# A change to a kernel

A Trainium2 kernel in raw Bass. Each change is traced through the code before it is run; then its result is given, and at the end why.

## The inputs

From the reference program:

~~~python
D_MODEL = 1024
BATCH = 1
SEQ = 256
DEPTH = 2
HEAD_DIM = 64
D_MIX = D_MODEL
POOL_WIDTH = D_MIX // 4
POOL_WINDOWS = (2, 4, 8, 16)
POOL_GROUP = POOL_WIDTH // len(POOL_WINDOWS)
MOBA_WIDTH = D_MIX // 4
MOBA_HEADS = MOBA_WIDTH // HEAD_DIM
MOBA_BLOCK = 256
MOBA_TOPK = 3
MOBA_QCHUNK = 32
DIL_WIDTH = D_MIX // 4
DIL_HEADS = DIL_WIDTH // HEAD_DIM
DILATIONS = ((128, 1), (512, 4), (2048, 16))
CONV_WIDTH = D_MIX - POOL_WIDTH - MOBA_WIDTH - DIL_WIDTH
CONV_KERNEL = 31
ROPE_THETA = 500000.0
ROPE_DIMS = HEAD_DIM // 4
D_FF = 2816
RMS_EPS = 1e-6
LN_EPS = 1e-5
NEG_INF = -1e30
OFF_POOL = 0
OFF_MOBA = OFF_POOL + POOL_WIDTH
OFF_DIL = OFF_MOBA + 3 * MOBA_WIDTH
OFF_CONV = OFF_DIL + 3 * DIL_WIDTH
D_IN = OFF_CONV + 2 * CONV_WIDTH
GRID_W = 64
CTX_LEN = 256
EPS = 1e-6
NEG_INF_2 = -1e30
MIX_WIDTH = D_MODEL
A_GROUPS = 4
A_CHUNK = 128
A_WIDTH = MIX_WIDTH // 2
A_GDIM = A_WIDTH // A_GROUPS
B_HEADS = 8
B_WIDTH = MIX_WIDTH - A_WIDTH
B_HDIM = B_WIDTH // B_HEADS
def setup_inputs(seed=0):
    out = dict(first_inputs(seed))
    for name, value in second_inputs(seed + 1).items():
        if name != "x":
            out[name + "_2"] = value
    return out
def setup_inputs(seed=0):
    import zlib
    import numpy as np
    out = dict(_drawn_inputs(seed))
    spreads = {}
    factors = {'conv_b': 6.396,
     'conv_ln_b': 8.0,
     'a_b_s_2': 3.235,
     'a_v_g_2': 5.624,
     'b_rpb_2': 6.343,
     'c_q_g_2': 8.0,
     'c_k_g_2': 8.0,
     'conv_b_2': 5.417}
    for name, (base, spread) in spreads.items():
        noise = np.random.default_rng([zlib.crc32(name.encode()), seed]).standard_normal(out[name].shape)
        drawn = base * np.exp(spread * noise) if base else spread * noise
        out[name] = __import__('jax').numpy.asarray(drawn.astype(out[name].dtype))
    for name, factor in factors.items():
        out[name] = (out[name] * factor).astype(out[name].dtype)
    return out
~~~

## The kernel

This version passes the check below. Parts that the changes do not touch are left out, as marked.

~~~python
from contextlib import ExitStack
import numpy as np
import concourse.bass as bass
from concourse import mybir
F = mybir.dt.float32
R = mybir.dt.float32r
I32 = mybir.dt.int32
ACT = mybir.ActivationFunctionType
ALU = mybir.AluOpType
AX = mybir.AxisListType.X
MUL, ADD, SUB = ALU.mult, ALU.add, ALU.subtract
DEPTH = 2
# ... lines 13 to 22 left out
    at, out = 0, {}
# ... lines 24 to 29 left out
        self.sem, self.step, self.count, self.at, self.known = sem, step, 0, {}, False
    def tick(self, key):
        self.count += self.step
        self.also(key)
        return self.sem, self.step
# ... lines 35 to 50 left out
def weight_order():
# ... lines 52 to 60 left out
    for l in range(DEPTH):
# ... lines 62 to 64 left out
        else:
            out += [("w_qkv", j) for j in (0, 1, 4, 2, 3, 5)]
            out += [("w_out_c", j) for j in range(4)]
# ... lines 68 to 71 left out
def program(nc, a, out):
    with ExitStack() as ctx:
        def sb(name, shape, dt=F):
            return ctx.enter_context(nc.sbuf_tensor("s_" + name, shape, dt))
        raw = sb("raw", [128, SLOTS, 2048])
        wh = sb("wh", [128, SLOTS, 2048], R)
        wl = sb("wl", [128, SLOTS, 2048], R)
        X = sb("X", [128, 2, 8, 256])
        xx = sb("xx", [128, 2, 8, 512], R)
        xh, xl = xx[:, 0, :, :], xx[:, 1, :, :]
        big = sb("big", [128, 11264])
        hh = sb("hh", [128, 2, 512], R)
        hl = sb("hl", [128, 2, 512], R)
        tmp = sb("tmp", [128, 6, 512])
        aux = sb("aux", [128, 2, 512])
        ropes = sb("ropes", [128, 2, 256])
        ca_at, ca_n = columns(C_ALL)
        c1_at, c1_n = columns(C_ONE)
        c2_at, c2_n = columns(C_TWO)
        v_at, v_n = columns(VECS)
        ca = sb("ca", [128, ca_n])
        cb = sb("cb", [128, max(c1_n, c2_n)])
        vec = sb("vec", [128, v_n])
        st = sb("st", [128, 8, 16])
# ... lines 96 to 101 stand in the diff
        ps = [ctx.enter_context(nc.psum_tensor(f"ps{i}", [128, 512], F)) for i in range(8)]
        gain_dram = nc.dram_tensor("gain_dram", [4, 16, 128], F).ap()
        signals = []
        def signal(name, step=1):
            signals.append(Signal(ctx.enter_context(nc.semaphore("s_" + name)), step))
            return signals[-1]
        vec_in, ca_in, pos_in = (signal(n, 16) for n in ("vec_in", "ca_in", "pos_in"))
        norm_in, x_in = signal("norm_in", 16), [signal(f"x_in{i}", 16) for i in range(2)]
        first_raw = [signal(f"first_raw{i}", 16) for i in range(2)]
        cb_in, ctx_in, out_done = (signal(n, 16) for n in ("cb_in", "ctx_in", "out_done"))
        raw_in = [signal(f"raw_in{i}", 16) for i in range(SLOTS)]
        ada_in = [signal(f"ada_in{i}", 16) for i in range(2)]
        bias_in = [signal(f"bias_in{i}", 16) for i in range(4)]
        gains_out, gains_copied = signal("gains_out", 16), signal("gains_copied")
        gain_in = {key: signal("gain_in_" + "".join(map(str, key)), 16) for key in
                   ("final", ("m", 0, 0), ("m", 0, 1), ("f", 0, 0), ("f", 0, 1), ("m", 1, 0))}
        product = signal("product")
        w_high, x_high, squared, rooted = (signal(n) for n in ("w_high", "x_high", "squared", "rooted"))
        gated, copied, exped, turned = (signal(n) for n in ("gated", "copied", "exped", "turned"))
        half, shifted, table = (signal(n) for n in ("half", "shifted", "table"))
        evened = signal("evened")
        w_low, x_low, summed, scaled = (signal(n) for n in ("w_low", "x_low", "summed", "scaled"))
        normed, hidden, resid, tapped = (signal(n) for n in ("normed", "hidden", "resid", "tapped"))
# ... lines 125 to 130 stand in the diff
        rows_in, rows_summed = signal("rows_in", 16), signal("rows_summed")
        multiplied, folded = signal("multiplied"), signal("folded")
        def const(name):
            i, n = ca_at[name]
            return ca[:, i:i + n]
        def one(name):
            i, n = c1_at[name]
            return cb[:, i:i + n]
# ... lines 139 to 146 left out
        def pair(ap):
            return ap.rearrange("p (a t) -> p a t", t=256)
        def both(t):
            return t.unsqueeze(1).to_broadcast([128, 2, 256])
        def T(i):
            return tmp[:, i, :]
# ... lines 153 to 156 left out
        order = weight_order()
        unit = {nj: u for u, nj in enumerate(order)}
        four = unit["ffn2_down", 11]
        place, taken_from, given_to, last, now = [], [], {}, {}, -1
        for u, (name, j) in enumerate(order):
            if u == unit["w_out_c", 3]:
                last[3] = unit["w_qkv", 5]
            p = min(range(4 if u < four and name != "w_out" or u >= unit["w_out_c", 3] else 3),
# ... lines 165 to 185 left out
        def out_both(k, lo):
            return xh[:, k, lo:lo + 256], xl[:, k, lo:lo + 256]
# ... lines 188 to 194 left out
        Ys = [by_token(big[:, 2048 * q:2048 * q + 2048]) for q in range(2)]
# ... lines 196 to 209 left out
        before = {("mix", 0): ("ffn1", 0), ("ffn2", 0): ("mix", 0), ("ffn1", 1): ("ffn2", 0), ("mix", 1): ("ffn1", 1),
                  ("ffn2", 1): ("mix", 1), ("final", 0, 0): ("ffn2", 1)}
        def gain(s, k):
            return v({"mix": "mix_norm"}.get(s[0], s[0] + "_norm"), 8 * s[1] + k)
        def ada_buf(f):
            return big[:, 5632 + 2048 * (f % 2):7680 + 2048 * (f % 2)]
        hc = big[:, 0:572].rearrange("p (c t) -> p c t", t=286)
        yc = big[:, 572:1084].rearrange("p (c t) -> p c t", t=256)
        qk = {n: big[:, 1084 + 512 * i:1596 + 512 * i] for i, n in enumerate(("qd", "kd", "qm", "km"))}
        vs = {n: big[:, 3132 + 512 * i:3644 + 512 * i].rearrange("p (a f) -> p a f", f=256)
              for i, n in enumerate(("vd", "vm"))}
        U = big[:, 9728:10272].rearrange("p (c t) -> p c t", t=272)
        W1 = big[:, 10272:10816].rearrange("p (c t) -> p c t", t=272)
        W2 = aux[:, :, :].rearrange("p a t -> p (a t)")[:, 0:544].rearrange("p (c t) -> p c t", t=272)
        cos1, sin1 = ropes[:, 0, :], ropes[:, 1, :]
        strips = big[:, 10816:11136]
        strip_c = strips[:, 22:278].rearrange("p (k n) -> p k n", k=8)
        def c_strip(k, i):
            return strips[:, 32 * k + 22 - 2 * i:32 * k + 54 - 2 * i]
        def ones_strip(v):
            return strips[:, 283 - v:315 - v]
        rows = X[:, 1, :, :]
# ... lines 232 to 237 stand in the diff
        Ke = big[:, 2048:4096].rearrange("p (c t) -> p c t", t=512)
        Ve = big[:, 4096:6144].rearrange("p (a f) -> p a f", f=512)
        Ue = big[:, 6144:8192].rearrange("p (c t) -> p c t", t=512)
        VA = big[:, 8192:10240].rearrange("p (a f) -> p a f", f=512)
        bias_at = [aux[:, 0, :], aux[:, 1, :], big[:, 10240:10752], big[:, 10752:11264]]
        Qo = big[:, 0:2048].rearrange("p (c t) -> p c t", t=256)
        Ko = big[:, 2048:3072].rearrange("p (c t) -> p c t", t=512)
        Vo = big[:, 3072:4096].rearrange("p (a f) -> p a f", f=256)
        k_places = [big[:, 10240:10752], big[:, 10752:11264], cb[:, 768:1280], cb[:, 1280:1792]]
# ... lines 247 to 340 left out
        def even_heads():
            heads = []
            for h in range(16):
                rb, c, ctx_ = 64 * (h % 2), h % 8 // 2, h // 8
                heads.append({
                    "keys": 256 if ctx_ else 512,
                    "mask": None if ctx_ else lambda q, h=h: pair(bias_at[h % 4])[:, q, :],
# ... lines 348 to 351 left out
                    "qk_in": [copied["even", "qk", 7, 1]], "v_in": [copied["even", "v", h % 8 // 4, 1]]})
            return Attention(
                "even", heads, [big[:, 8192 + 512 * i:8704 + 512 * i] for i in range(4)],
                [tmp[:, 2 * i:2 * i + 2, :].rearrange("p a t -> p (a t)") for i in range(2)],
                lambda p: out_both(4 + p % 4, 256 * (p // 4)), (0, 1, 2, 3), (4, 5), (6, 7))
        def odd_heads():
            heads = []
            for h in range(16):
                kv, rb, c = h // 4, 64 * (h % 2), h // 2
                heads.append({
                    "keys": 512, "mask": None,
                    "q": lambda q, rb=rb, c=c: Qo[rb:rb + 64, c, 128 * q:128 * q + 128],
                    "k": k_places[kv][rb:rb + 64, :],
# ... lines 365 to 371 stand in the diff
                [big[:, 8192 + 1024 * i:9216 + 1024 * i] for i in range(2)],
                lambda p: out_both(p, 0), (4, 5, 6, 7), (0, 1), (2, 3))
        def sync(sp):
            def load(*which):
                for name, j in which:
                    u = unit[name, j]
                    if u >= SLOTS:
                        sp.wait_ge(*w_low[u - SLOTS])
                    sp.dma_start(raw[:, u % SLOTS, :], a[name][j]).then_inc(*raw_in[u % SLOTS].tick(u))
            first, second = a[order[0][0]][order[0][1]], a[order[1][0]][order[1][1]]
            sp.dma_start(raw[:, 0, 0:1024], first[:, 0:1024]).then_inc(*first_raw[0].tick(0))
            sp.dma_start(X[:, 1, 0:4, :], a["x"][:, 0:4, :]).then_inc(*x_in[0].tick(0))
            sp.dma_start(X[:, 1, 4:8, :], a["x"][:, 4:8, :]).then_inc(*x_in[1].tick(0))
            sp.dma_start(raw[:, 0, 1024:2048], first[:, 1024:2048]).then_inc(*raw_in[0].tick(0))
            sp.dma_start(ca[:, :], a["c_all"]).then_inc(*ca_in.tick(0))
            sp.dma_start(raw[:, 1, 0:1024], second[:, 0:1024]).then_inc(*first_raw[1].tick(1))
            sp.dma_start(raw[:, 1, 1024:2048], second[:, 1024:2048]).then_inc(*raw_in[1].tick(1))
            load(*order[2:3])
            sp.dma_start(ropes[:, 0, :].bitcast(I32), a["pos"]).then_inc(*pos_in.tick(0))
            load(*order[3:4])
            load(*order[4:7])
            sp.dma_start(ada_buf(0), a["w_ada"][0]).then_inc(*ada_in[0].tick(0))
            load(*order[7:9])
            sp.dma_start(ada_buf(1), a["w_ada"][1]).then_inc(*ada_in[1].tick(1))
            load(*order[9:10])
            sp.dma_start(cb[:, 0:c1_n], a["c_one"]).then_inc(*cb_in.tick("one"))
            second = unit["ffn2_gate", 12] + 3
            load(*order[10:second])
            sp.wait_ge(*product[("mix", 1), "out", 3])
            sp.dma_start(cb[:, 0:c2_n], a["c_two"]).then_inc(*cb_in.tick("two"))
            sp.dma_start(X[:, 1, :, :], a["ctx"]).then_inc(*ctx_in.tick(0))
            wo = unit["w_out_ab", 0]
            load(*order[second:wo + 1])
            sp.wait_ge(*resid["pre", 0, 0, 3])
            for h in range(4):
                sp.dma_start(bias_at[h], a["bias"][h]).then_inc(*bias_in[h].tick(h))
            load(*order[wo + 1:wo + 3])
# ... lines 409 to 415 stand in the diff
            sp.wait_ge(*out_done[3])
        def tensor(pe):
            freed = {}
            def claim(b):
                if b in freed:
                    pe.wait_ge(*freed[b])
            def mm(o, lhsT, rhs, start, stop):
                return pe.matmul(o, lhsT, rhs, start=start, stop=stop, skip_group_check=True)
            def mm3(o, lh, ll, rh, rl, start, stop):
                mm(o, ll, rh, start, False)
                mm(o, lh, rl, False, False)
                return mm(o, lh, rh, False, stop)
            def idle_products(b, n, values):
                claim(b)
                for _ in range(n):
                    mm(ps[b][:, 0:256], values[:, 0:128], values, True, True)
            def x_cols(k, lo, n):
                return xh[:, k, lo:lo + n], xl[:, k, lo:lo + n]
            def w_cols(u, k, lo, n):
                return wide(wh, u)[:, k, lo:lo + n], wide(wl, u)[:, k, lo:lo + n]
            def chunks(u, banks, keys, N, x_waits=None, k_major=False, lo=0, aside={}, at=None, last=True):
                pe.wait_ge(*w_low[u])
                one_bank = len(banks) == 1
                for b in banks:
                    if at is None or at[1]:
                        claim(b)
                steps = [(k, c) for k in range(8) for c in range(2)] if k_major else \
                    [(k, c) for c in range(2) for k in range(8)]
                for n, (k, c) in enumerate(steps):
                    if n in aside:
                        aside[n]()
# ... lines 447 to 452 left out
                    m = mm3(ps[b][:, off:off + N], *w_cols(u, k, 128 * c, 128), *x_cols(k, lo, N), start, k == 7)
# ... lines 454 to 457 left out
            def halves(u, banks, key, x_waits=None, aside={}):
                pe.wait_ge(*w_low[("first half", u) if u < 2 else u])
                for b in banks:
                    claim(b)
                steps = [(k, c) for k in range(8) for c in range(2)] if x_waits or u == 1 else \
                    [(k, c) for c in range(2) for k in range(8)]
                for n, (k, c) in enumerate(steps):
# ... lines 465 to 471 left out
                    W, L = w_cols(u, k, 128 * c, 128)
# ... lines 473 to 477 left out
            def tokens(u, banks, keys, tiles, x_waits=None, together=False, aside={}, last=True, source=None):
# ... lines 479 to 484 left out
                for n, (k, i) in enumerate(steps):
# ... lines 486 to 494 left out
                    W, L = w_cols(u, k, 0, 256)
# ... lines 496 to 549 left out
            def spread(key, t, b, after):
                pe.wait_ge(*scaled[key, "diag"])
                claim(b)
                mm(ps[b][:, 0:256], const("mean256"), T(t)[:, 0:256], True, True).then_inc(*product.tick((key, "rs")))
# ... lines 554 to 580 left out
            def bound_turn(B, *ps_):
                for p in ps_:
                    b = turn_bank[B][p]
                    claim(b)
                    pe.wait_ge(*normed[norm_of(B), p // 2 * 2 + 1])
# ... lines 586 to 589 left out
                    m.then_inc(*product.tick((norm_of(B), "turn", p)))
                    freed[b] = x_low[norm_of(B), p]
            def ctx_tokens(i):
# ... lines 593 to 597 left out
                m.then_inc(*product.tick(("ctx tokens", i)))
                freed[b] = copied["ctx tokens", i]
            def turn(s, p):
                b = p
                prev = before[s]
                claim(b)
                pe.wait_ge(*resid[prev, p if prev[0] == "mix" else 2 * (p // 2) + 1])
                for t in range(2):
                    for c in range(2):
                        m = pe.transpose(ps[b][:, 256 * c + 128 * t:256 * c + 128 * t + 128],
                                         Xt[:, t, 256 * p + 128 * c:256 * p + 128 * c + 128], const("ident"))
                m.then_inc(*product.tick((s, "turn", p)))
                freed[b] = x_low[s, "x", 2 * p + 1]
# ... lines 611 to 680 left out
            def scores(H, p):
                for q in range(2):
                    for h, hd in H.pair_of(p):
# ... lines 684 to 687 left out
                        mm(H.score(h, q), hd["q"](q), hd["k"](hd["W"][q]), True, True).then_inc(
# ... lines 689 to 702 left out
            def values(H, p):
# ... lines 704 to 710 left out
                for kc in range(nkc):
                    for h, hd in H.pair_of(p):
                        lo = 128 if hd["W"][0] <= 128 * kc else 0
# ... lines 714 to 717 left out
            def unit_scores(A, u):
                for j, (q, off, n) in enumerate(A.parts(u)):
                    for i, hd in A.pair_of(u):
# ... lines 721 to 724 left out
                        mm(ps[A.bank(u, i)][:, off:off + n], hd["q"](q), hd["k"], True, True).then_inc(
# ... lines 726 to 754 left out
            def attend(A, n):
                if n < len(A.units):
                    unit_scores(A, n)
                if n >= 3:
                    unit_values(A, n - 3)
                if 2 <= n < len(A.units) + 2:
                    unit_turns(A, n - 2)
            def mixer(l):
# ... lines 763 to 765 left out
                def project(j, after, x_waits=None, aside={}):
                    b = at["in", j]
                    chunks(unit["w_in", 9 * l + j], [b], [(s, "in", j)], 256, x_waits, x_waits is not None, aside=aside)
                    freed[b] = after
                def rope(n, t):
# ... lines 771 to 773 left out
                    mm(ps[b][:, :], const("rope1"), T(t), True, True).then_inc(*product.tick((s, "rope", n)))
# ... lines 775 to 836 left out
            def out_proj(l, name, streams, x_waits, aside):
# ... lines 838 to 923 left out
            def turn_tile(t):
                B = ("m", 1, 0)
                for k in range(8):
                    if k % 2 == 0:
                        claim(4 + k // 2)
                        pe.wait_ge(*normed[norm_of(B), t + 2 * (k // 4)])
                    m = pe.transpose(turned_tile(t, k), Ys[0][:, t, 128 * k:128 * k + 128], const("ident"))
                    if k % 2:
                        m.then_inc(*product.tick((norm_of(B), "turn", t, k // 2)))
                        freed[4 + k // 2] = x_low[norm_of(B), t, k // 2]
            def out_tiles():
                B = ("m", 1, 0)
                for t in range(2):
                    for j in range(4):
                        u, bank = unit["w_out_c", j], 2 * t + j // 2
                        pe.wait_ge(*w_low[u])
                        if j % 2 == 0:
                            claim(bank)
                        for k in range(8):
# ... lines 943 to 947 left out
                            W, L = w_cols(u, k, 0, 256)
# ... lines 949 to 957 left out
            def odd():
# ... lines 959 to 970 left out
                def root(x, t, b, at):
                    pe.wait_ge(*squared["odd", x])
                    if at == 0:
                        claim(b)
                    for n in range(4):
                        m = mm(ps[b][:, at + 2 * n:at + 2 * n + 2], T(t)[:, 128 * n:128 * n + 128], const("headcols"),
                               True, True)
                    m.then_inc(*product.tick(("odd", "root", x)))
                    freed[b] = rooted["odd", x]
                def scale(x, t, b):
                    claim(b)
# ... lines 982 to 997 stand in the diff
                def step1():
                    scale("k0", 0, 5)
                    scale("k1", 1, 3)
# ... lines 1001 to 1023 stand in the diff
                out_tiles()
            C = ("pre", 0, 1)
            def gain_lines_():
                claim(4)
                pe.wait_ge(*modulated[0])
                pe.wait_ge(*modulated[1])
                for i, (l, c) in enumerate(((0, 16), (0, 40))):
                    pe.transpose(ps[4][0:16, 128 * i:128 * i + 128], mod[:, l, c:c + 8, :].rearrange("p k s -> p (k s)"),
                                 const("ident"))
                pe.transpose(ps[4][0:8, 256:384], mod[:, 1, 16:24, 0], const("ident"))
                pe.transpose(ps[4][0:8, 384:512], v("final_norm", 0, 8), const("ident")).then_inc(*product.tick("gain lines"))
# ... lines 1035 to 1041 left out
            idle_products(0, 8, big[:, 0:256])
            for l in range(DEPTH):
# ... lines 1044 to 1047 left out
                else:
                    ffn("ffn2", l, None, {2: lambda: (stat(C, 3, 5, summed[C]), gain_lines_()), 3: lambda: spread(C, 4, 6, normed[C, 3]),
# ... lines 1050 to 1058 left out
            for p in range(4):
                claim(4 + p)
                for t in range(2):
                    for c in range(2):
                        m = pe.transpose(ps[4 + p][:, 256 * c + 128 * t:256 * c + 128 * t + 128],
                                         Xs[0][:, t, 256 * p + 128 * c:256 * p + 128 * c + 128], const("ident"))
                m.then_inc(*product.tick(("out x", p)))
            for p in range(4):
                claim(p)
                pe.wait_ge(*normed["out", p // 2 * 2 + 1])
                for t in range(2):
                    for c in range(2):
                        m = pe.transpose(ps[p][:, 256 * c + 128 * t:256 * c + 128 * t + 128],
                                         Ys[0][:, t, 256 * p + 128 * c:256 * p + 128 * c + 128], const("ident"))
                m.then_inc(*product.tick(("out y", p)))
        def scalar(act):
# ... lines 1075 to 1088 left out
            def fill():
# ... lines 1090 to 1094 left out
                if f % 12 == 11:
# ... lines 1096 to 1098 left out
                    act.activation(tmp[:, 5, 0:256], ps[7][:, 256:512], ACT.Copy).then_inc(*half.tick(g))
# ... lines 1100 to 1103 left out
            def x_high_parts(s, p):
                for c in range(2):
                    act.wait_ge(*product[s, "turn", p])
# ... lines 1107 to 1163 left out
            def ffn(tag, l, aside={}, beside_down={}):
# ... lines 1165 to 1167 left out
                for j in range(11):
# ... lines 1169 to 1174 left out
                    act.wait_ge(*normed[s, "g", j])
# ... lines 1176 to 1205 left out
            def turned_out(H, p):
                for h, hd in H.pair_of(p):
                    for q in range(2):
# ... lines 1209 to 1211 left out
                        W = hd["W"][q]
# ... lines 1213 to 1228 left out
            def unit_turned(A, u):
                for i, hd in A.pair_of(u):
# ... lines 1231 to 1233 left out
                    src = ps[A.tbank[i]][:, :]
                    if A.units[u][1] is None:
                        src, dst = (src.rearrange("p (q c t) -> p q c t", q=2, t=128),
                                    A.pt(u, i).rearrange("p c (q t) -> p q c t", t=128))
                    else:
                        src, dst = src.rearrange("p (c t) -> p c t", t=128), A.pt(u, i)
                    act.activation(dst, src, ACT.Copy).then_inc(*turned.tick((A.name, u, i)))
            def attend(A, n, between=None):
                if 1 <= n <= len(A.units):
                    unit_exps(A, n - 1)
                if between:
                    between()
                if n >= 3 and A.ends(n - 3):
                    out_high(A, A.units[n - 3][0])
                if 2 <= n < len(A.units) + 2:
                    unit_turned(A, n - 2)
            def mixer(l):
# ... lines 1251 to 1255 left out
                def copy(j, n, t):
                    act.wait_ge(*product[s, "in", j])
                    act.activation(T(t), ps[at["in", j]][:, :], ACT.Copy).then_inc(*copied.tick((s, n)))
# ... lines 1259 to 1275 left out
                act.wait_ge(*roped[s, "qd"])
# ... lines 1277 to 1281 left out
                act.wait_ge(*roped[s, "kd"])
# ... lines 1283 to 1333 left out
            def spread_norm(key, s, tiles, b, mods, parts=range(4)):
                for p in parts:
                    t = T(tiles[p])
                    for n in range(2):
                        A, B = mods(2 * p + n, s)
                        act.wait_ge(*normed[key, p])
# ... lines 1340 to 1348 left out
            def ctx_squares():
# ... lines 1350 to 1355 left out
                for b in range(4):
                    if b == 3:
                        act.wait_ge(*summed[C, 1])
                    act.activation(pair(T((3, 4, 5, 4)[b])), stream(b, 1), ACT.Square).then_inc(*squared.tick((C, b)))
# ... lines 1360 to 1363 left out
            def ctx_tokens(i):
                act.wait_ge(*product["ctx tokens", 2 if i < 2 else 3])
# ... lines 1366 to 1407 left out
            def bound_high(B, mods, *ps_):
                q = B[2]
                for p in ps_:
                    for c in range(2):
                        A, S = mods(2 * p + c, q)
                        act.wait_ge(*product[norm_of(B), "turn", p])
# ... lines 1414 to 1416 left out
            def even():
# ... lines 1418 to 1429 left out
                for j in (2, 3):
                    for n in range(2):
                        act.wait_ge(*product["even", "va", j, n])
                        act.activation(VA[:, 2 * n:2 * n + 2, 256 * (j - 2):256 * (j - 2) + 256],
                                       pair(ps[{0: 4, 1: 0}[n] + j - 2][:, :]), ACT.Gelu_apprx_tanh).then_inc(
# ... lines 1435 to 1496 left out
            def conv_ffn(l, streams, aside, chain):
# ... lines 1498 to 1520 left out
                for j in range(11):
# ... lines 1522 to 1539 left out
                    if j in aside:
                        gains(aside[j], y_out[("m", 0, 1), 3])
# ... lines 1542 to 1550 left out
            def odd():
# ... lines 1552 to 1564 left out
                def square(x, t, b, ready):
                    act.wait_ge(*product[ready])
                    if x == "q3":
                        act.wait_ge(*roped["odd", "k"])
                    act.activation(T(t), ps[b][:, :], ACT.Square).then_inc(*squared.tick(("odd", x)))
                def root(x, n, at):
                    act.wait_ge(*product["odd", "root", {"k0": "k1", "q0": "q1"}.get(x, x)])
                    act.activation(hcol[:, 16 * n:16 * n + 8], ps[{"q3": 1}.get(x, 2)][:, at:at + 8], ACT.Sqrt,
                                   bias=v("eps6")).then_inc(*rooted.tick(("odd", x)))
                def copy(x, t, b, gain, key):
                    act.wait_ge(*product["odd", "scale" if x[0] == "k" else "root", {"q0": "q1"}.get(x, x)])
                    act.activation(T(t), ps[b][:, :], ACT.Copy, scale=v(gain)).then_inc(*copied.tick(key))
                square("k0", 0, 6, ("odd", "k", 0))
                square("k1", 1, 7, ("odd", "k", 1))
                root("k0", 0, 0)
                root("k1", 1, 8)
                square("q0", 2, 0, ("odd", "q", 0))
                square("q1", 3, 1, ("odd", "q", 1))
                copy("k0", 0, 6, "k_g", ("odd", "k raw", 0))
                copy("k1", 1, 7, "k_g", ("odd", "k raw", 1))
# ... lines 1585 to 1597 stand in the diff
                    act.wait_ge(*copied["odd", "k ctx", 1])
                    act.activation(k_places[kv][0:64, :], Ko[64 * (kv % 2):64 * (kv % 2) + 64, kv // 2, :],
                                   ACT.Copy).then_inc(*copied.tick(("odd", "k", kv)))
                square("q3", 0, 5, ("odd", "q", 3))
                high_after(u[3])
                copy("q2", 4, 4, "q_g", ("odd", "q", 2))
                root("q3", 2, 0)
                copy("q3", 0, 5, "q_g", ("odd", "q", 3))
                attend(H, 0)
                attend(H, 1)
                for n in range(2):
                    act.wait_ge(*product["odd", "v", n])
                    act.activation(Vo[:, 2 * n:2 * n + 2, :], pair(ps[2 + n][:, :]), ACT.Copy).then_inc(
                        *copied.tick(("odd", "v", n)))
                gains(("m", 1, 0), y_out[("f", 0, 0), 3])
                for n in range(2, len(H.units) + 3):
                    attend(H, n)
# ... lines 1615 to 1633 left out
                def tile_high(t):
                    for k in range(8):
                        A, S = pre_ffn(1)(k, 0)
                        act.wait_ge(*product[norm_of(B), "turn", t, k // 2])
# ... lines 1638 to 1644 left out
                high_after(unit["w_out_c", 0])
# ... lines 1646 to 1657 left out
            def sines(which):
                act.wait_ge(*angle["sin", which])
                act.activation(ropes[:, which, :], aux[:, 0, 256:512], ACT.Sin).then_inc(*copied.tick(("sin", which)))
# ... lines 1661 to 1694 left out
            for p in range(4):
                act.wait_ge(*product["out x", p])
                act.activation(X[:, 1, 2 * p:2 * p + 2, :], pair(ps[4 + p][:, :]), ACT.Copy).then_inc(
                    *copied.tick(("out x", p)))
        def vector(dve):
# ... lines 1700 to 1716 left out
                    dve.tensor_scalar(t[:, 128 * t_:128 * t_ + 128], const("ident"), R_[:, 2 + t_:3 + t_], 256.0, MUL,
                                      MUL).then_inc(*scaled.tick((key, "diag")))
# ... lines 1719 to 1737 left out
                    dve.tensor_scalar(T(4)[:, 128 * t:128 * t + 128], const("ident"), Rc[:, t:t + 1], 256.0, MUL,
                                      MUL).then_inc(*scaled.tick((s, "diag")))
# ... lines 1740 to 1774 left out
            def hid_low(s, n, hid, j, q):
                dve.wait_ge(*x_high[s, "h", n])
                dve.tensor_tensor(pair(hl[:, n % 2, :]), hid[:, 2 * j:2 * j + 2, 256 * q:256 * q + 256],
                                  f32(pair(hh[:, n % 2, :])), SUB).then_inc(*x_low.tick((s, "h", n)))
# ... lines 1779 to 1783 left out
            def ffn(tag, l, aside={}, beside_down={}):
                s = (tag, l)
                hid = big[:, 0:NF * 256].rearrange("p (c t) -> p c t", t=256)
                for j in range(11):
# ... lines 1788 to 1798 left out
                    dve.tensor_tensor(pair(T(j % 2)), pair(T(j % 2)), both(Rb), MUL).then_inc(*normed.tick((s, "g", j)))
# ... lines 1800 to 1803 left out
                    dve.tensor_tensor(hid[:, 2 * j:2 * j + 2, :], pair(T(j % 2)), pair(T(2 + j % 2)), MUL).then_inc(
# ... lines 1805 to 1828 left out
            def remainders(which):
                C1, C2 = 6.28125, 1015 / 2.0 ** 19
                C3 = float(np.float32(2 * np.pi - C1 - C2))
                if not which:
                    dve.wait_ge(*copied["sin", 1])
# ... lines 1834 to 1838 left out
                angles_done(dve.tensor_scalar(rr, rr, 3.1415925, -3.1415925, ALU.min, ALU.max), ("sin", which))
            def rope_pair(x, m, t, b, dst, cos, sin, t2, final):
                dve.wait_ge(*product[m])
                dve.tensor_tensor(pair(t2), pair(ps[b][:, :]), both(sin), MUL).then_inc(*roped.tick((*x, "sin")))
                dve.tensor_tensor(pair(dst), pair(t), both(cos), MUL).then_inc(*roped.tick((*x, "cos")))
                dve.wait_ge(*roped[(*x, "cos")])
                dve.tensor_tensor(dst, dst, t2, ADD).then_inc(*roped.tick(final))
            def masks(H, p):
                for h, hd in H.pair_of(p):
# ... lines 1848 to 1862 left out
                    for q in range(2):
                        c = cols(2 * h + q)
                        if hd["mask"]:
                            dve.wait_ge(*masked[H.name, h, q])
                            src = H.e(h, q, hd["W"][q])
                        else:
                            dve.wait_ge(*product[H.name, "s", h, q if H.banks2(h) else 1])
                            src = H.score(h, q)
                        dve.tensor_reduce(c[:, 0:1], src, AX, ALU.max, negate=True).then_inc(
# ... lines 1872 to 1887 left out
            def unit_maxima(A, u):
                for i, hd in A.pair_of(u):
# ... lines 1890 to 1900 left out
                    dve.tensor_reduce(A.stat(u, "max", i, 0, n), S[:, :].rearrange("p (j w) -> p j w", j=n) if n > 1 else
                                      S[:, :], AX, ALU.max, negate=True).then_inc(
# ... lines 1903 to 1921 left out
            def attend(A, n):
                if 2 <= n < len(A.units) + 2:
                    unit_divide(A, n - 2)
                if n < len(A.units):
                    unit_maxima(A, n)
                if n >= 3 and A.ends(n - 3):
                    out_low(A, A.units[n - 3][0])
            def mixer(l):
# ... lines 1930 to 1934 left out
                dve.tensor_tensor(hc[:, :, 30:286], pair(ps[at["in", 7]][:, :]), both(Rb), MUL).then_inc(
# ... lines 1936 to 1938 left out
                dve.tensor_tensor(pair(T(4)), pair(ps[at["in", 8]][:, :]), both(Rb), MUL).then_inc(*mixed.tick((s, "g")))
                dve.wait_ge(*copied["sin", 0])
                dve.tensor_tensor(cosR, cos1, Rb, MUL).then_inc(*mixed.tick((s, "cos")))
                dve.tensor_tensor(sinR, sin1, Rb, MUL).then_inc(*mixed.tick((s, "sin")))
# ... lines 1943 to 1946 left out
                dve.tensor_tensor(U[:, :, 16:272], pair(ps[at["in", 0]][:, :]), both(Rb), MUL).then_inc(
# ... lines 1948 to 1950 left out
                dve.tensor_tensor(hc[:, :, 30:286], hc[:, :, 30:286], pair(T(4)), MUL).then_inc(*mixed.tick((s, "h")))
                low_after(unit["w_in", 9 * l])
                taps = [(k, c) for k in range(31) for c in range(2)]
                def conv(n):
                    for k, c in taps[:n]:
                        wk = v("conv_w", 62 * l + 2 * k + c)
                        src = hc[:, c, k:k + 256]
# ... lines 1958 to 1967 left out
                def rope(n, t):
                    dve.wait_ge(*(roped[s, {"kd": "qd", "qm": "kd", "km": "qm"}[n]] if n != "qd" else mixed[s, "sin"]))
# ... lines 1970 to 2073 left out
            def modulation(l):
# ... lines 2075 to 2079 left out
                for n, (c, f) in enumerate(((1, 0), (2, 1), (4, 2), (5, 3))):
                    src = mod[:, l, 8 * c:8 * c + 8, :]
# ... lines 2082 to 2091 left out
            def spread_norm(key, s, tiles, b, parts=range(4)):
                for p in parts:
# ... lines 2094 to 2096 left out
                    dve.tensor_tensor(pair(T(tiles[p])), stream(p, s), both(ps[b][:, 0:256]), MUL).then_inc(
# ... lines 2098 to 2123 left out
            def bound_sum(B, n):
# ... lines 2125 to 2129 left out
                dve.tensor_reduce(bound(q, ("sum", n)), m, AX, ADD).then_inc(*summed.tick((B, n)))
# ... lines 2131 to 2143 left out
            def bound_norm(B):
# ... lines 2145 to 2147 left out
                for b in range(4):
                    dve.wait_ge(*resid[(*B, b)])
                    dve.tensor_scalar(half_of(Ys[q], b), half_of(Xs[q], b), bound(q, ("over", 1))[:, b % 2:b % 2 + 1],
                                      None, MUL).then_inc(*normed.tick((norm_of(B), b)))
# ... lines 2152 to 2170 left out
            def even():
# ... lines 2172 to 2190 left out
                for t in range(4):
                    src, c = VA[:, t, :], cols(t)
                    for j in (2, 3):
                        dve.wait_ge(*gated["even", "va", j, t // 2])
                    dve.bn_stats(c[:, 0:6], src).then_inc(*centred.tick(("even", "stats", t)))
# ... lines 2196 to 2200 left out
                    dve.tensor_scalar(src, src, c[:, 6:7], c[:, 1:2], SUB, MUL).then_inc(*centred.tick(("even", "y", t)))
                    dve.wait_ge(*centred["even", "y", t])
                    dve.tensor_tensor(src, src, two("a_v_g"), MUL).then_inc(*centred.tick(("even", t)))
# ... lines 2204 to 2248 left out
            def conv_ffn(l, streams, chain):
# ... lines 2250 to 2271 left out
                def multiply(j):
                    for c in range(ns):
                        dst = (hid[:, 2 * j + c:2 * j + c + 1, :] if ns == 2 else hid[:, 2 * j:2 * j + 2, :])
# ... lines 2275 to 2304 left out
            def odd():
# ... lines 2306 to 2319 left out
                cos2, sin2 = two("cos2"), two("sin2")
# ... lines 2321 to 2325 left out
                def root(x, t, n):
                    c = hcol[:, 16 * n:16 * n + 16]
                    dve.wait_ge(*rooted["odd", x])
                    dve.reciprocal(c[:, 8:16], c[:, 0:8]).then_inc(*scaled.tick(("odd", x, "r")))
                    dve.wait_ge(*scaled["odd", x, "r"])
                    dve.tensor_scalar(T(t).rearrange("p (n f) -> p n f", f=64),
                                      c[:, 8:16].unsqueeze(2).to_broadcast([128, 8, 64]), 0.125 if x[0] == "k" else 1.0,
                                      None, MUL).then_inc(*scaled.tick(("odd", x)))
# ... lines 2334 to 2351 stand in the diff
                root("k1", 1, 1)
                scale("k0", 0, 5, ("odd", "k raw", 0))
                scale("k1", 1, 3, ("odd", "k raw", 1))
                q_root("q0", 2)
                q_root("q1", 0)
                low_after(u[4])
                turn_k(0)
# ... lines 2359 to 2375 stand in the diff
                    attend(H, n)
                low_after(u[5])
                B = ("m", 1, 0)
                def tile_evict(t, h):
                    b = t + 2 * h
                    dve.wait_ge(*squared[B, "y", b])
                    dve.wait_ge(*gain_in[B][0])
                    dve.tensor_tensor(half_of(Ys[0], b), ps[2 * t + h][:, :], gain_rows[B][h], MUL).then_inc(
                        *y_out.tick((B, b)))
                def tile_sum(t, n):
                    dve.wait_ge(*squared[B, "yx"[n], t + 2])
                    dve.tensor_reduce(tile_bound(("sum", n), t), tile_bound("yx"[n], t), AX, ADD).then_inc(
# ... lines 2388 to 2399 left out
                def tile_norm(t):
                    tile_sum(t, 1)
                    tile_over(t, 1)
                    for b in (t, t + 2):
                        dve.wait_ge(*resid[(*B, b)])
                        dve.tensor_scalar(half_of(Ys[0], b), half_of(Xs[0], b), tile_bound(("over", 1), t), None,
                                          MUL).then_inc(*normed.tick((norm_of(B), b)))
# ... lines 2407 to 2428 left out
                low_after(unit["w_out_c", 0])
                tile_evict(1, 0)
                tile_low(0)
                tile_sum(1, 0)
                tile_evict(1, 1)
                tile_resid(1)
                tile_norm(1)
                tile_low(1)
                low_after(unit["w_out_c", 1])
# ... lines 2438 to 2443 stand in the diff
            enter(("mix", 0))
            mixer(0)
            ffn("ffn2", 0)
            enter(("ffn1", 1))
            ffn("ffn1", 1)
            enter(("mix", 1))
            mixer(1)
            ffn("ffn2", 1, {10: lambda: modulation(0)}, {0: lambda: modulation(1), 1: ctx_sums, 2: ctx_root} | {
# ... lines 2452 to 2477 left out
            for b in range(4):
                dve.wait_ge(*y_out[O, b])
                dve.tensor_scalar(half_of(Ys[0], b), half_of(Ys[0], b), bound(0, ("over", 0))[:, b % 2:b % 2 + 1], None,
                                  MUL).then_inc(*normed.tick(("out", b)))
# ... lines 2482 to 2488 left out
        def gpsimd(pool):
            pool.memset(big[:, 0:256], 0.0).then_inc(*cleared.tick("idle"))
# ... lines 2491 to 2531 left out
            for h in range(8):
# ... lines 2533 to 2536 left out
                pool.tensor_tensor(t, t, both(two("near")), ADD).then_inc(*biased.tick(h))
# ... lines 2538 to 2552 left out
def _constants():
    def swap(half, size):
        m = np.zeros((128, 128), np.float32)
        for o in range(128):
            d = o % 64
            if d < half:
                m[o + half, o] = -1.0
            elif d < size:
                m[o - half, o] = 1.0
        return m
# ... lines 2563 to 2592 left out
    return c_all.astype(np.float32), [m.astype(np.float32) for m in c_one], [m.astype(np.float32) for m in c_two]
def _layout(i):
# ... lines 2595 to 2615 left out
    const = np.broadcast_to(np.array([[1e-6, 1e-5]], np.float32), (128, 2))
# ... lines 2617 to 2624 left out
    key = np.arange(256)[None, None, :]
# ... lines 2626 to 2657 left out
~~~

## The check

Each version is built for the chip and then run in the instruction-level simulator with its race detector on. The run must end, and the outputs must be finite and agree with the reference within bounds. A version can fail by a data race, a semaphore race, a deadlock, NaN or inf, wrong values, a read of memory that it has not written, or a refusal by the build. The simulator fills memory that was never written with NaN and refuses most reads of bytes that still belong to an earlier tile. The race detector takes semaphore waits and drains, with what follows from them, as order. Queue order serves between TensorE's matmuls and transposes, except in the row-tile case below; on another engine it does not order a compute instruction's write after an earlier compute instruction's read, whatever the distance. It also counts as data races, when nothing orders them, two engines on one PSUM bank and 32-partition quadrant, reads included; two matmuls from different row tiles of one tiling mode into one bank and quadrant; and two Pool instructions in which different Q7 cores both read or both write the same 16 partitions, the cores being counted from each operand's start partition. A wait on an engine's compute instruction covers its earlier compute instructions. Most reads of SBUF or PSUM bytes last written under another tensor's name are refused, padding included.

## Change 1, to the kernel above

~~~diff
--- before.py
+++ after.py
@@ -96,6 +96,7 @@
         mod = sb("mod", [128, 2, 48, 2])
         pick = sb("pick", [128, 24])
         tiny = sb("tiny", [128, 1])
+        turn_sign = sb("turn_sign", [128, 1])
         rcol = sb("rcol", [128, 8])
         hcol = sb("hcol", [128, 48])
         bcol = sb("bcol", [128, 2, 24])
@@ -125,6 +126,8 @@
         added, picked = signal("added"), signal("picked")
         roped, masked, row_max, divided = (signal(n) for n in ("roped", "masked", "row_max", "divided"))
         raw_max = signal("raw_max")
+        k_swapped, q_swapped = signal("k_swapped", 16), [signal(f"q_swapped{j}", 16) for j in range(4)]
+        k_twice, signed = signal("k_twice", 16), signal("signed")
         modulated, angle, centred, mixed = (signal(n) for n in ("modulated", "angle", "centred", "mixed"))
         y_out, shifted_low = (signal(n) for n in ("y_out", "shifted_low"))
         biased, cleared = (signal(n) for n in ("biased", "cleared"))
@@ -232,6 +235,8 @@
         def row_sum(f):
             return big[:, 9728 + 256 * (f % 4):9984 + 256 * (f % 4)]
         q_over = ropes[:, 0, 0:32]
+        def swapped(j):
+            return big[:, 8192 + 512 * j:8704 + 512 * j]
         def ln_col(t):
             return bcol[:, t, 0:16]
         Qe = big[:, 0:2048].rearrange("p (c t) -> p c t", t=512)
@@ -365,7 +370,7 @@
                     "v": lambda kc, kv=kv: Vo[:, kc, 64 * kv:64 * kv + 64],
                     "over": lambda q, n=1, h=h, c=c: q_over[:, 4 * c + 2 * q + h % 2:4 * c + 2 * q + h % 2 + n],
                     "over_in": scaled["odd", f"q{c // 2}", "r"],
-                    "qk_in": [roped["odd", "q", c // 2], copied["odd", "k", 3], mixed["odd", "k", 3]],
+                    "qk_in": [roped["odd", "q", c // 2], copied["odd", "k", 3], k_twice["odd", "k", 3]],
                     "v_in": [copied["odd", "v", 1]]})
             return Attention(
                 "odd", heads, [big[:, 4096 + 512 * i:4608 + 512 * i] for i in range(4)],
@@ -409,7 +414,29 @@
             for h in range(4, 8):
                 sp.wait_ge(*masked["even", h // 2 * 2 - 3, h % 2])
                 sp.dma_start(bias_at[h % 4], a["bias"][h]).then_inc(*bias_in[h % 4].tick(h))
-            load(*order[wo + 3:])
+            after = unit["w_out_c", 2]
+            load(*order[wo + 3:after])
+            def swap(dst, src, done, key):
+                for at in range(0, 128, 32):
+                    to = at + 32 - 64 * (at // 32 % 2)
+                    sp.dma_start(dst[to:to + 32], src[at:at + 32]).then_inc(*done.tick(key))
+            for n in range(2):
+                sp.wait_ge(*normed["odd", f"k{n}"])
+            swap(pair(T(5)), tmp[:, 0:2, 0:256], k_swapped, "k")
+            for j in range(2):
+                sp.wait_ge(*copied["odd", "q", j])
+                swap(swapped(j), T(2 + j), q_swapped[j], j)
+            load(*order[after:after + 1])
+            for kv in range(4):
+                sp.wait_ge(*roped["odd", "k"])
+                sp.wait_ge(*copied["odd", "k ctx", 1])
+                sp.dma_start(k_places[kv][64:128, :], Ko[64 * (kv % 2):64 * (kv % 2) + 64, kv // 2, :]).then_inc(
+                    *k_twice.tick(("odd", "k", kv)))
+            load(*order[after + 1:after + 2])
+            for j in range(2, 4):
+                sp.wait_ge(*copied["odd", "q", j])
+                swap(swapped(j), T((4, 0)[j - 2]), q_swapped[j], j)
+            load(*order[after + 2:])
             for p in range(4):
                 sp.wait_ge(*resid["out", p])
                 sp.dma_start(out[:, 2 * p:2 * p + 2, :], X[:, 1, 2 * p:2 * p + 2, :]).then_inc(*out_done.tick(p))
@@ -982,16 +1009,9 @@
                     pe.wait_ge(*scaled["odd", x])
                     for n in range(4):
                         at = slice(128 * n, 128 * n + 128)
-                        m = mm(ps[b][:, at], T(t)[:, at], const("ident"), True, True)
+                        m = pe.transpose(ps[b][:, at], T(t)[:, at], const("ident"))
                     m.then_inc(*product.tick(("odd", "scale", x)))
                     freed[b] = normed["odd", x]
-                def turn(x, t, b, lo, n):
-                    if lo == 0:
-                        claim(b)
-                    pe.wait_ge(*(normed["odd", x] if x[0] == "k" else copied["odd", "q", int(x[1])]))
-                    mm(ps[b][:, lo:lo + n], const("rope2"), T(t)[:, 0:n], True, True).then_inc(
-                        *product.tick(("odd", "turn", x)))
-                    freed[b] = roped["odd", x, "sin"]
                 def step0():
                     root("k0", 0, 2, 0)
                     root("k1", 1, 2, 8)
@@ -1001,23 +1021,15 @@
                     root("q0", 2, 2, 0)
                     root("q1", 3, 2, 8)
                 def step2():
-                    turn("k0", 0, 6, 0, 256)
-                    turn("k1", 1, 6, 256, 256)
                     root("q2", 4, 2, 0)
                 def step3():
-                    turn("q0", 2, 6, 0, 512)
-                    turn("q1", 3, 7, 0, 512)
                     root("q3", 0, 1, 0)
-                def step4():
-                    turn("q2", 4, 6, 0, 512)
-                def step5():
-                    turn("q3", 0, 7, 0, 512)
                 chunks(u[2], [4], [("odd", "q", 2)], 256, aside={3: step0, 11: step1})
                 freed[4] = copied["odd", "q", 2]
                 chunks(u[3], [5], [("odd", "q", 3)], 256, aside={3: step2})
                 freed[5] = copied["odd", "q", 3]
                 tokens(u[5], [2, 3], [("odd", "v", 0), ("odd", "v", 1)], (0, 1, 2, 3),
-                       aside={1: step3, 9: step4, 17: step5, 23: lambda: attend(H, 0), 25: lambda: attend(H, 1)})
+                       aside={1: step3, 23: lambda: attend(H, 0), 25: lambda: attend(H, 1)})
                 freed[2], freed[3] = copied["odd", "v", 0], copied["odd", "v", 1]
                 for n in range(2, len(H.units) + 3):
                     attend(H, n)
@@ -1585,13 +1597,13 @@
                 high_after(u[4])
                 root("q0", 2, 0)
                 root("q1", 0, 8)
+                copy("q0", 2, 0, "q_g", ("odd", "q", 0))
+                copy("q1", 3, 1, "q_g", ("odd", "q", 1))
                 square("q2", 4, 4, ("odd", "q", 2))
                 high_after(u[2])
                 for n in range(2):
                     act.wait_ge(*normed["odd", f"k{n}"])
                     act.activation(Ko[:, n, 256:512], T(n)[:, 256:512], ACT.Copy).then_inc(*copied.tick(("odd", "k ctx", n)))
-                copy("q0", 2, 0, "q_g", ("odd", "q", 0))
-                copy("q1", 3, 1, "q_g", ("odd", "q", 1))
                 root("q2", 1, 0)
                 for kv in range(4):
                     act.wait_ge(*roped["odd", "k"])
@@ -2334,18 +2346,24 @@
                 def scale(x, t, b, key):
                     dve.wait_ge(*copied[key])
                     dve.tensor_tensor(T(t), T(t), ps[b][:, :], MUL).then_inc(*normed.tick(("odd", x)))
-                def turn_q(j, t, b):
-                    x = ("odd", f"q{j}")
+                def turn_q(j, t):
+                    x, dst, turned_by = ("odd", f"q{j}"), big[:, 512 * j:512 * j + 512], swapped(j)
                     dve.wait_ge(*copied["odd", "q", j])
-                    dve.wait_ge(*roped[("odd", "q", j - 2) if j >= 2 else ("odd", "k")])
-                    rope_pair(x, ("odd", "turn", f"q{j}"), T(t), b, big[:, 512 * j:512 * j + 512], cos2, sin2,
-                              T((5, 1)[j % 2]), ("odd", "q", j))
+                    dve.tensor_tensor(pair(dst), pair(T(t)), both(cos2), MUL).then_inc(*roped.tick((*x, "cos")))
+                    dve.wait_ge(*q_swapped[j][j])
+                    dve.scalar_tensor_tensor(out=pair(turned_by), in0=pair(turned_by), scalar=turn_sign[:, 0:1],
+                                             in1=both(sin2), op0=MUL, op1=MUL).then_inc(*roped.tick((*x, "sin")))
+                    dve.wait_ge(*roped[(*x, "sin")])
+                    dve.tensor_tensor(dst, dst, turned_by, ADD).then_inc(*roped.tick(("odd", "q", j)))
                 def turn_k(n):
                     x, at = f"k{n}", slice(256 * n, 256 * n + 256)
-                    dve.wait_ge(*product["odd", "turn", "k1"])
-                    dve.tensor_tensor(T(5)[:, at], ps[6][:, at], sin2, MUL).then_inc(*roped.tick(("odd", x, "sin")))
+                    dve.wait_ge(*normed["odd", x])
                     dve.tensor_tensor(Ko[:, n, 0:256], T(n)[:, 0:256], cos2, MUL).then_inc(*roped.tick(("odd", x, "cos")))
-                    dve.wait_ge(*roped["odd", x, "cos"])
+                    dve.wait_ge(*k_swapped["k"])
+                    dve.wait_ge(*signed[0])
+                    dve.scalar_tensor_tensor(out=T(5)[:, at], in0=T(5)[:, at], scalar=turn_sign[:, 0:1], in1=sin2,
+                                             op0=MUL, op1=MUL).then_inc(*roped.tick(("odd", x, "sin")))
+                    dve.wait_ge(*roped["odd", x, "sin"])
                     dve.tensor_tensor(Ko[:, n, 0:256], Ko[:, n, 0:256], T(5)[:, at], ADD).then_inc(
                         *roped.tick(("odd", "k")))
                 root("k0", 0, 0)
@@ -2359,17 +2377,12 @@
                 turn_k(1)
                 q_root("q2", 1)
                 low_after(u[2])
-                for kv in range(4):
-                    dve.wait_ge(*roped["odd", "k"])
-                    dve.wait_ge(*copied["odd", "k ctx", 1])
-                    dve.tensor_copy(k_places[kv][64:128, :], Ko[64 * (kv % 2):64 * (kv % 2) + 64, kv // 2, :]).then_inc(
-                        *mixed.tick(("odd", "k", kv)))
-                turn_q(0, 2, 6)
-                turn_q(1, 3, 7)
+                turn_q(0, 2)
+                turn_q(1, 3)
                 q_root("q3", 2)
                 low_after(u[3])
-                turn_q(2, 4, 6)
-                turn_q(3, 0, 7)
+                turn_q(2, 4)
+                turn_q(3, 0)
                 attend(H, 0)
                 attend(H, 1)
                 for n in range(2, len(H.units) + 3):
@@ -2438,6 +2451,7 @@
                 low_after(unit["w_out_c", 2])
                 low_after(unit["w_out_c", 3])
             enter_first(("ffn1", 0))
+            dve.tensor_reduce(turn_sign[:, :], const("rope2"), AX, ADD, negate=True).then_inc(*signed.tick(0))
             dve.tensor_reduce(pick[:, :], const("ident").rearrange("p (g j) -> p j g", g=4)[:, 0:24, :], AX, ADD).then_inc(
                 *picked.tick(0))
             ffn("ffn1", 0, {2: lambda: (angles(), whole_turns(0.0)), 3: lambda: remainders(1), 5: lambda: whole_turns(0.25), 6: lambda: remainders(0)})
~~~

### Trace

1. Hunks in order.
 - SBUF gains `turn_sign` [128,1].
 - Semaphores gained: `k_swapped`, `q_swapped[0..3]`, `k_twice` (step 16) and `signed` (step 1).
 - `swapped(j)` names big[8192+512j : 8704+512j].
 - `qk_in` now waits on `k_twice["odd","k",3]` instead of `mixed`.
 - The sync queue splits its last load and adds the swap DMAs and the k_places upper-half DMAs.
 - PE: `scale` uses `pe.transpose`; `turn`, step4 and step5 are removed.
 - ACT: the q0 and q1 copies move up.
 - DVE: `turn_q` and `turn_k` are rewritten, and the `tensor_copy` loop into k_places is removed.
 - DVE: `turn_sign` is reduced from `const("rope2")` beside `pick`.

2. Sizes and names. `turn_sign` holds 4 bytes per partition, so growth is trivial. Seven semaphores are added against the 256 on the core, of which some are reserved; the printed signals stay below that.

3. Partition map of `swap`. at=0 gives to=32; at=32 gives 0; at=64 gives 96; at=96 gives 64. The halves of each 64-row head are exchanged. For k, `pair(T(5))[to:to+32]` is [32,2,256] and `tmp[:, 0:2, 0:256][at:at+32]` is [32,2,256]. For q both sides are [32,512]. The shapes agree.

4. Sign. Is the row sum the right one? In `swap(half, size)` of `_constants`, m[o+half,o] = -1 and m[o-half,o] = +1. If rope2 uses half 32 and size 64 (its call is left out), row d<32 sums to +1 and row d>=32 to -1. `negate=True` gives -1 for d<32 and +1 for d>=32. The old product gave -x[o+32] for d<32 and +x[o-32] otherwise, so the new form equals it. Gain and norm are already in T when the swap is taken, as they were before.

5. `turn_sign` order. The next line reads `const("ident")` from the same `ca` without a wait, so `ca` has been waited for by then. Its reader has `dve.wait_ge(*signed[0])` in `turn_k`, and `turn_q` follows on the same engine. Written and awaited.

6. k swap. Sync waits for normed k0 and k1, then writes T(5). Those DVE instructions waited for `copied[... "k raw"]` on ACT, which waited for PE's scale products, so earlier users of T(5) on those engines are covered. Four DMAs raise `k_swapped` 16, 32, 48, 64. The key "k" is ticked four times. `("odd","k")` is likewise ticked twice while ACT's k_places copies need both halves, so a key stands for its last tick, here 64. The Trainium skill's DMA page warns that intermediate values prove nothing when DMAs share a semaphore; 64 is the full total.

7. `turn_k`. n=0: Ko[:,0,0:256] is written after `normed`; then k_swapped and signed are awaited, T(5)[:,0:256] is multiplied in place, and `roped[...,"sin"]` is awaited before the add. That wait covers the earlier cos write too. n=1 uses columns 256:512. All operands are SBUF, start at partition 0, and the scalar is [128,1] fp32.

8. T(0) reuse. Does `square("q3", 0, ...)` overwrite T(0) under the swap DMA? It waits for `roped["odd","k"]`, which follows DVE's k_swapped wait. The ACT reads for "k ctx" are covered by the `copied["odd","k ctx",1]` wait in the kv loop.

9. q swaps. j=0 reads T(2), j=1 T(3), j=2 T(4), j=3 T(0), each after `copied["odd","q",j]`. Each has its own semaphore and a total of 64. `turn_q` writes Qo columns 512j after the same copied wait, multiplies `swapped(j)` in place after q_swapped, and adds after "sin". PE reads Qo only after `roped["odd","q",c//2]`.

10. Is big[8192:10240] free? It is odd's pt area too. ACT first writes pt in `unit_turned` at attend 2, behind PE's turn, which follows DVE's `unit_divide`; that sits after `turn_q(3)` on DVE. Tenants before odd (VA and even's attention among them) lie before the k products in the PE, ACT and DVE chain that ends in copied q. Lines 1552-1564 and 2306-2319 are left out, so an early scratch there cannot be excluded; no printed name uses that range in odd.

11. k_places upper halves. Sync waits for `roped["odd","k"]` and `copied["odd","k ctx",1]`, the removed DVE waits exactly. ACT writes partitions 0:64, the DMA 64:128. PE waits for k_twice at 64 before any head. Ko is overwritten only after the attention.

12. Removed PE waits and banks. Bank 6 was freed by k0's sin and bank 7 by q1's; now whatever the k projection left holds. The readers of ps[6] and ps[7] are ACT's squares and "k raw" copies. The scores into 6 and 7 wait for roped q and k_twice, which follow "k raw" through normed k. Banks 3 and 5 keep `freed[b] = normed["odd", x]`. The transpose gives in.T @ identity, the same values, with fp32 output.

13. Does sync block itself? The order in odd is q_kv units 0,1,4,2,3,5, then w_out_c 0..3; number them 0 to 9. With three slots, loading unit u waits for w_low[u-3]. w_out_c 0 and 1 (6, 7) wait for units 3 and 4 (w_qkv 2 and 3). If `low_after(u[4])` split u[4] itself, the k product would precede its own weights, since that line stands after `scale("k0")`. So it splits the unit that takes u[4]'s place, unit 5; u[2] leads to unit 6 and u[3] to unit 7.

14. On that reading units 3 and 4 are split ahead of the k work, and no wait of the first load depends on the swaps. w_out_c 2 (8) waits for unit 5, which DVE does in `low_after(u[4])` before `turn_k(0)`. w_out_c 3 (9) waits for unit 6, done in `low_after(u[2])` before `turn_q(0)` and needing no q2 swap. The q2 and q3 swaps follow it, and the next load waits for unit 7, done before `turn_q(2)`. With four slots every wait is earlier. No cycle appears.

15. ACT move. The copies of q0 and q1 wait for product root q1, already awaited by `root("q1", 0, 8)` just above. No new blocking arises, and the early copies feed the sync queue in time.

16. Weighing. Nothing printed leaves an access unordered or a wait unmet. The riskiest new access is the DMA into `swapped(j)`, closed on the front by `sp.wait_ge(*copied["odd", "q", j])` and at the back by DVE's `q_swapped[j][j]` wait ahead of attention. The forecast is a pass, with the unseen slot bookkeeping and early odd scratch as the remaining risk.

Verdict before the run: it passes the check (chance of passing: 80 in 100).

### Result

The version passed the check. It also gave the right result on a Trainium2 chip.

## Why change 1 passed

A near version failed with a data race:

~~~text
RaceCondition: Single-core race (core 0)
READ(s_tmp) without proper synchronization with prior op WRITE(s_tmp) which is DVE instruction #1342, but this READ is only synchronized with DVE instructions through #1341.
Prior Instruction I-18526 : DVE TensorTensor wait:S[s_copied]>=45 out=[dt.float32@s_tmp_set:[[3072, 128], [1, 512]]] in=[dt.float32@s_tmp_set:[[3072, 128], [1, 512]], dt.float32@ps5_set:[[512, 128], [1, 512]]] op=AluOpType.mult  update:S[s_normed]++1
[cut]
~~~

From that version to this one:

~~~diff
--- before.py
+++ after.py
@@ -2358,4 +2358,5 @@
                 def turn_k(n):
                     x, at = f"k{n}", slice(256 * n, 256 * n + 256)
+                    dve.wait_ge(*normed["odd", x])
                     dve.tensor_tensor(Ko[:, n, 0:256], T(n)[:, 0:256], cos2, MUL).then_inc(*roped.tick(("odd", x, "cos")))
                     dve.wait_ge(*k_swapped["k"])
~~~

The easiest place to break was `turn_k`'s first read, of `T(n)[:, 0:256]`. DVE itself writes that tile in `scale("k0", 0, 5, ...)` and `scale("k1", 1, 3, ...)`.

Before the change, `dve.wait_ge(*product["odd", "turn", "k1"])` carried the order. PE's `turn` had first waited on `normed["odd", x]`, and a wait on a PE instruction covers its earlier ones. The change removes those matmuls. The new `dve.wait_ge(*k_swapped["k"])` stands only after the cos multiply, so `dve.wait_ge(*normed["odd", x])` must restore the order directly.

The near version lacks exactly that line. Its message names DVE instruction #1342, I-18526, a multiply with `ps5_set` as input and an increment of `s_normed`, which fits `scale("k0", 0, 5, ...)`. The READ is not printed; it is likely the cos multiply of `turn_k(0)`.

The deciding rule comes from the check and the message: DVE queue order is not accepted for this read after a write. The Trainium skill's Vector page agrees that the pipeline drain does not make such a read safe, but reports that one intervening DVE op removed the stale read it measured. Other DVE work stands between here, so harm to the near version on a chip is not run and unclear.

The trace in hindsight. Step 7 decided it: `Ko[:,0,0:256]` "is written after `normed`". It does not say why the wait became necessary; step 12 names the removed PE waits only in its heading, without noting that DVE's old product wait inherited `normed` from them.

Step 12 is false in "Bank 6 was freed by k0's sin and bank 7 by q1's": the calls to `turn` end with q2 on bank 6 and q3 on bank 7, so the last entries were those sin keys.

Step 4 is false for q in "Gain and norm are already in T when the swap is taken": the ACT copy of q into T applies only `scale=v(gain)`, and q's norm is kept apart in `q_over`, which the attention takes as `"over"`. Only k has both in T; the order of the swap is not affected.

Steps 13 and 14 rest on a guessed reading of `low_after` and an assumed slot count. Step 10 rests partly on left-out lines. The pass settles their doubts about deadlock and early scratch for this program in the simulator.

To carry over. When a cross-engine step is removed, list what its completion wait also implied, including the consumer engine's own earlier writes. On DVE, give each later read of those bytes a wait that stands before it.
